# A change to a kernel

A Trainium2 kernel in raw Bass. Each change is traced through the code before it is run; then its result is given, and at the end why.

## The inputs

From the reference program:

~~~python
D_MODEL = 1024
BATCH = 1
SEQ = 128
DEPTH = 1
DEC_BATCH = 1
DEC_SEQ = 2048
PAST_LEN = 128
GRID_W = 64
N_DIR = 2
D_MIX = D_MODEL
NORM_EPS = 1e-6
D_LRU = D_MIX // 4
LRU_BLOCKS = 4
LRU_BW = D_LRU // LRU_BLOCKS
CONV_W = 4
LRU_C = 8.0
D_RW = 3 * D_MIX // 8
RW_HD = 64
RW_HEADS = D_RW // RW_HD
RW_R_W = 64
RW_R_A = 64
RW_R_G = 128
RW_GN_EPS = 64e-5
D_GLA = D_MIX - D_LRU - D_RW
GLA_HEADS = 4
GLA_DV = D_GLA // GLA_HEADS
GLA_DK = GLA_DV // 2
D_GLA_K = GLA_HEADS * GLA_DK
GLA_R = 16
GLA_TAU = 16.0
GLA_CHUNK = 64
RW_COLS = 3 * D_RW + 2 * RW_R_W + 2 * RW_R_A + RW_R_G
GLA_COLS = 2 * D_GLA_K + 2 * D_GLA + N_DIR * GLA_R
N_IN = 2 * D_LRU + RW_COLS + GLA_COLS
N_EXPERTS = 16
D_EXPERT = 1024
EC_FACTOR = 2
kernel_name = 'hybrid_lru_rwkv7_gla_ec_moe_diffusion_step'
~~~

The reference program's inputs, by name, type and shape:

~~~text
x_prompt: float32 [1, 128, 1024]
x_sample: float32 [1, 2048, 1024]
c: float32 [1, 1024]
state_lru: float32 [1, 1, 2, 256]
state_rwkv: float32 [1, 1, 2, 6, 64, 64]
state_gla: float32 [1, 1, 2, 4, 48, 96]
c_ctx: float32 [1024]
norm1_g: float32 [1, 1024]
norm2_g: float32 [1, 1024]
w_ada: float32 [1, 1024, 6144]
b_ada: float32 [1, 6144]
w_in: float32 [1, 1024, 3232]
lru_conv_w: float32 [1, 4, 256]
lru_conv_b: float32 [1, 256]
lru_wa: float32 [1, 2, 4, 64, 64]
lru_ba: float32 [1, 2, 256]
lru_wx: float32 [1, 2, 4, 64, 64]
lru_bx: float32 [1, 2, 256]
lru_lambda: float32 [1, 2, 256]
rw_mu: float32 [1, 2, 1536]
rw_w0: float32 [1, 2, 384]
rw_w2: float32 [1, 2, 64, 384]
rw_a0: float32 [1, 2, 384]
rw_a2: float32 [1, 2, 64, 384]
rw_g2: float32 [1, 128, 384]
rw_kk: float32 [1, 384]
rw_ka: float32 [1, 384]
rw_rk: float32 [1, 2, 6, 64]
rw_ln_w: float32 [1, 384]
rw_ln_b: float32 [1, 384]
gla_wg2: float32 [1, 2, 16, 192]
gla_bg: float32 [1, 2, 192]
gla_norm_w: float32 [1, 4, 96]
w_out: float32 [1, 1024, 1024]
w_router: float32 [1, 1024, 16]
w_gate: float32 [1, 16, 1024, 1024]
w_up: float32 [1, 16, 1024, 1024]
w_down: float32 [1, 16, 1024, 1024]
final_norm_g: float32 [1024]
~~~

## The kernel

This version passes the check below. Parts that the changes do not touch are left out, as marked.

~~~python
from contextlib import ExitStack
import numpy as np
import concourse.bass as bass
from concourse import mybir
F32 = mybir.dt.float32
F32R = mybir.dt.float32r
U32 = mybir.dt.uint32
ALU = mybir.AluOpType
ACT = mybir.ActivationFunctionType
AX = mybir.AxisListType
P = 128
D = 1024
KD = D // P
T_CTX, T_LAT = 128, 2048
T = T_CTX + T_LAT
# ... lines 16 to 18 left out
BANK = 512
# ... lines 20 to 22 left out
D_RW = RW_HEADS * RW_HD
GLA_HEADS, GLA_DK, GLA_DV = 4, 48, 96
D_GLA = GLA_HEADS * GLA_DV
# ... lines 26 to 31 left out
C = 64
NCH = T // C
NCH_CTX = T_CTX // C
LEVELS = 6
REC = 4 * C
N_EXP, D_EXP = 16, 1024
CAP_LAT, CAP_CTX = 2 * T_LAT // N_EXP, 2 * T_CTX // N_EXP
EPS = 1e-6
TOK_BLOCKS = [(b, min(BANK, T - b)) for b in range(0, T, BANK)]
class Stage:
# ... lines 42 to 50 left out
    def sb(self, name, shape, dt=F32):
        return self.stack.enter_context(self.nc.sbuf_tensor(f"{self.name}_{name}", shape, dt))
    def ps(self, name, shape=(P, BANK)):
        return self.stack.enter_context(self.nc.psum_tensor(f"{self.name}_{name}", list(shape), F32))
    def sem(self, name):
        self.sems[name] = self.nc.alloc_semaphore(name=f"{self.name}_{name}")
        return self.sems[name]
# ... lines 58 to 64 left out
        self.ident, self.g_row = st.sb("ident", [P, P]), st.sb("g", [P, D])
# ... lines 66 to 74 left out
def stage_modulation(nc, parts, c, c_ctx, w_ada, b_ada):
    NB, RING = MOD_FIRST // BANK, 4
    GROUPS, GAP = KD // 2, P // 4
    ROWS = GAP * (GROUPS - 1) + 2
    assert GROUPS == 4
    assert MOD_FIRST == 2 * D and NB == 4
    with Stage(nc, "mod") as st:
# ... lines 82 to 84 left out
        ones, picks = st.sb("ones", [ROWS, 2, P]), st.sb("picks", [ROWS, 2])
        acc, spread = [st.ps(f"acc{u}") for u in range(2)], [st.ps(f"spread{u}") for u in range(4)]
        cvec_in, bias_in, silu_done, ones_done = (st.sem(n) for n in ("cvec_in", "bias_in", "silu_done", "ones_done"))
        w_in = [st.sem(f"w_in{r}") for r in range(RING)]
        half_done, biased, spread_mm = st.sem("half_done"), st.sem("biased"), st.sem("spread_mm")
# ... lines 90 to 95 left out
        with st.block() as block:
# ... lines 97 to 122 left out
            def _(pe):
                def spread_out(b):
# ... lines 125 to 177 left out
        for j, step in enumerate(steps):
# ... lines 179 to 182 left out
    for at in range(2 * first):
# ... lines 184 to 188 left out
    for at in range(2 * last, tiles + behind):
# ... lines 190 to 206 left out
def project_norm(nc, parts, w_in, hT, vt):
    TILES = T // P
    with Stage(nc, "norm") as st:
        ident, scale_row, shift_row, x, x_in = parts.ident, parts.scale_row, parts.shift_row, parts.x, parts.x_in
# ... lines 211 to 344 left out
GREC = 4 * C
# ... lines 346 to 353 left out
def project_and_prepare(nc, a, hT, mods, proj, lact, mixT, rec, v_rows, decay, gate, bonus, vt, grec):
    NB = len(MIX_BLOCKS)
    UNITS = len(MIX_COLS) * NB
    W = MIX_BLOCKS[0][1]
# ... lines 358 to 383 left out
    with Stage(nc, "mix") as st:
# ... lines 385 to 389 left out
        ps = [st.ps(f"ps{b}") for b in range(4)]
# ... lines 391 to 401 left out
        ident, keep = at(P), at(BANK)
        shared = top
        ones = at(P)
# ... lines 405 to 538 left out
        with st.block() as block:
# ... lines 540 to 967 left out
            def _(act):
# ... lines 969 to 1025 left out
                def gates_out(b):
                    tn = MIX_BLOCKS[b][1]
                    for i in range(HP):
# ... lines 1029 to 1031 left out
                        act.copy(gat[i][:, 0:tn], ps[i][:, 0:tn]).then_inc(gate_out, 1)
# ... lines 1033 to 1048 left out
                def low_rank_out(m, d):
# ... lines 1050 to 1057 left out
                    act.activation(sg[d][:, 0:tn], ps[0][:, 0:tn], ACT.Sigmoid, bias=par[:, i, 4 + d:5 + d]).then_inc(sig_ready, 1)
                    act.wait_ge(a2_mm, 2 * m + d + 1)
                    act.activation(av[d][:, 0:tn], ps[1][:, 0:tn], ACT.Sigmoid, bias=par[:, i, 6 + d:7 + d]).then_inc(a_ready, 1)
                def key_norm_out(m):
# ... lines 1062 to 1067 left out
                    act.activation(rn[:, 0:tn], ps[3][:, 0:tn], ACT.Ln, bias=par[:, 0, 9:10]).then_inc(ln_done, 1)
                    act.wait_ge(ln_done, m + 1)
                    act.activation(rn[:, 0:tn], rn[:, 0:tn], ACT.Exp, scale=-0.5).then_inc(rn_ready, 1)
                def values_out(m):
# ... lines 1072 to 1074 left out
                    act.copy(vts[0:tn, :, :].rearrange("p x c -> p (x c)"), ps[3][0:tn, :]).then_inc(v_out, 1)
# ... lines 1076 to 1082 left out
                def totals(m, d):
# ... lines 1084 to 1089 left out
                    end = 0 if d else C - 1
                    act.copy(total[:, d, 0:tn // C].unsqueeze(2), in_chunks(sg[d][:, 0:tn])[:, :, end:end + 1]).then_inc(tot_done, 1)
                def turn_gd():
                    act.wait_ge(gd_in, 16)
                    act.copy(gd[0:2 * GLA_R, 0:T_CTX], qk_out[0:2 * GLA_R, 0:T_CTX]).then_inc(gd_turned, 1)
                    act.copy(gd[0:2 * GLA_R, T_CTX:T].rearrange("p (c r) -> p c r", r=GRID_H), column_major(qk_out[0:2 * GLA_R, :])).then_inc(gd_turned, 1)
                def gla_keys(x, part):
                    s = GLA_DK ** -0.5 if x % 2 == 0 else 1.0
                    if part == 0:
# ... lines 1099 to 1103 left out
                        act.activation(qk_out[:, 0:T_CTX], qk[:, 0:T_CTX], ACT.Copy, scale=s).then_inc(qk_copied, 1)
                    else:
                        act.activation(qk_out[:, T_CTX:T].rearrange("p (c r) -> p c r", r=GRID_H), column_major(qk), ACT.Copy, scale=s).then_inc(qk_copied, 1)
                def gla_magnitudes(g):
                    j, tn, u = g // GNB, GLA_BLOCKS[g % GNB][1], g % 2
                    act.wait_ge(gpar_in, 16 * 8)
                    for d in range(2):
# ... lines 1111 to 1113 left out
                        act.activation(gab[u][d][:, 0:tn], ps[2 * u + d][:, 0:tn], ACT.Abs, bias=gb[:, d, j:j + 1]).then_inc(absd, 1)
# ... lines 1115 to 1181 left out
            def _(dve):
                def keep_low(ct):
# ... lines 1184 to 1187 left out
                    dve.tensor_tensor(wlo[ct % 2][:, :, 0:width], raw[:, :, 0:width], whi[ct % 2][:, :, 0:width], ALU.subtract).then_inc(low, 1)
# ... lines 1189 to 1204 left out
                def modulation_out(q):
                    dve.wait_ge(mod_mm, q + 1)
                    dve.wait_ge(mod_b_in[q % 2], 16 * (q // 2 + 1))
                    dve.tensor_tensor(mod_row[q % 2][0:2, :], ps[q % 2][0:2, :], mod_row[q % 2][0:2, :], ALU.add).then_inc(mod_done, 1)
                def softplus():
                    e, y, y2, s, neg, pos = (soft_t[:, x, :] for x in (1, 0, 2, 3, 4, 5))
                    k = 0
                    def step(ins):
                        nonlocal k
                        k += 1
                        ins.then_inc(soft, 1)
                        dve.wait_ge(soft, k)
# ... lines 1217 to 1264 left out
                def lru_scan(q):
# ... lines 1266 to 1272 left out
                    if t0:
                        runs = [(0, tn, state if d else hid0[:, t0 - 1:t0])]
                        if d == 0:
                            dve.wait_ge(lru_end, q)
                    else:
                        runs = [(0, T_CTX, 0.0), (T_CTX, tn, carry[:, 0:1] if d else state)]
# ... lines 1279 to 1281 left out
                    if d == 0:
                        last.then_inc(lru_end, 1)
                        if t0 == 0:
                            dve.wait_ge(lru_end, q + 1)
                            dve.tensor_copy(ends[:, 0, i:i + 1], hid0[:, T_CTX - 1:T_CTX]).then_inc(ended, 1)
# ... lines 1287 to 1335 left out
                def sums(m):
# ... lines 1337 to 1342 left out
                    for d in range(2):
                        dve.wait_ge(cum_ready, 2 * m + d + 1)
                        dve.tensor_tensor(ebm[d][:, 0:tn], cum[d][:, 0:tn], sg[d][:, 0:tn], ALU.subtract).then_inc(arg_ready, 1)
                def bonus_value(m):
# ... lines 1347 to 1350 left out
                    dve.tensor_tensor(v, ps[2][:, 0:tn], v, ALU.mult).then_inc(bonus_out, 1)
# ... lines 1352 to 1397 left out
                def gla_bias(g):
                    j, tn, u = g // GNB, GLA_BLOCKS[g % GNB][1], g % 2
                    for d in range(2):
# ... lines 1401 to 1403 left out
                        dve.tensor_scalar(gx[u][d][:, 0:tn], ps[2 * u + d][:, 0:tn], gb[:, d, j:j + 1], 0.0, ALU.add, ALU.min).then_inc(biased, 1)
                def gla_sums(g):
                    tn, u = GLA_BLOCKS[g % GNB][1], g % 2
                    for d in range(2):
                        dve.wait_ge(lnd, 2 * g + d + 1)
                        dve.wait_ge(biased, 2 * g + d + 1)
                        dve.tensor_tensor(gx[u][d][:, 0:tn], gx[u][d][:, 0:tn], gab[u][d][:, 0:tn], ALU.subtract).then_inc(la_done, 1)
# ... lines 1411 to 1416 left out
                for n in range(SLOTS):
# ... lines 1418 to 1456 left out
                    if m is not None:
                        sums(m)
# ... lines 1459 to 1465 left out
                    if n == GLA_AT + 2:
                        zero_gla()
                    g = item(n, GLA_AT + 5, GLA_STEP, GLA_N)
                    if g is not None:
                        gla_sums(g)
                    g = item(n, GLA_AT + 4, GLA_STEP, GLA_N)
                    if g is not None:
                        gla_bias(g)
# ... lines 1474 to 1480 stand in the diff
    NL = LEVELS - 1
    NB = 3
# ... lines 1483 to 1489 stand in the diff
    with Stage(nc, "scn") as st:
        con = st.sb("con", [P, W])
        per_d = 2 * C + LEVELS * C
        later = [con[:, g * per_d:g * per_d + C] for g in range(G)]
        upto = [con[:, g * per_d + C:g * per_d + 2 * C] for g in range(G)]
        m_lev = [con[:, g * per_d + 2 * C:(g + 1) * per_d].rearrange("p (l s) -> p l s", l=LEVELS) for g in range(G)]
        eye = con[:, G * per_d:G * per_d + C]
        plain = [st.sb(f"plain{u}", [P, G * UN, REC]) for u in range(NB)]
        SV = [st.sb(f"SV{u}", [P, G, UN, 2, C]) for u in range(NB)]
        Vc = [st.sb(f"Vc{u}", [P, G, UN, C]) for u in range(NB)]
        LM = [[st.sb(f"LM{g}{u}", [P, UN, LEVELS, C]) for g in range(G)] for u in range(2)]
        Ti, Ui = ([[st.sb(f"{x}{g}{u}", [P, UN, C]) for g in range(G)] for u in range(2)] for x in ("T", "U"))
        Ys, KR, Xs, Sd = ([st.sb(f"{x}{g}", [P, UN, C]) for g in range(G)] for x in ("Ys", "KR", "X", "Sd"))
# ... lines 1503 to 1508 left out
        gcon = st.sb("gcon", [P, WG])
# ... lines 1510 to 1514 left out
        QF, KF = ([st.sb(f"{x}{g}", [P, LEVELS, GN, C]) for g in range(G)] for x in ("QF", "KF"))
# ... lines 1516 to 1520 left out
        bank = [st.ps(f"b{b}") for b in range(8)]
# ... lines 1522 to 1537 left out
        con_in, rec_in, grec_in, plain_in = st.sem("con_in"), rings("rec_in"), rings("grec_in"), rings("plain_in")
# ... lines 1539 to 1550 left out
        att_a, att_b, masked, folded, att_sum, go_mm, go_done, gs_done = (each(n) for n in (
# ... lines 1552 to 1566 left out
        with st.block() as block:
            @block.sync
            def _(sp):
                def load(c):
# ... lines 1571 to 1575 left out
                    for g in range(G):
                        rows = slice(at[g] * C, at[g] * C + C)
                        for j in range(GN):
                            sp.dma_start(grc[u][:, g, j, :].rearrange("p (f t) -> p f t", t=C), grec[j, :, :, rows]).then_inc(grec_in[u], 16)
                    for g in range(G):
                        rows = slice(at[g] * C, at[g] * C + C)
                        sp.dma_start(SV[u][HIGH, g, :, :, :].rearrange("t j h v -> t (j h v)"), v_rows[rows, :]).then_inc(rec_in[u], 16)
                        for h in range(2):
                            sp.dma_start(Vc[u][HALVES[h], g, :, :], v_rows[rows, :].rearrange("t (j h v) -> h t j v", h=2, j=UN)[h]).then_inc(rec_in[u], 16)
                            sp.dma_start(gv[u][HALVES[h], g, :, :], vt[rows, :].rearrange("t (j h x) -> h t j x", h=2, j=GN)[h]).then_inc(grec_in[u], 16)
                def store(c):
                    u, at = c % 2, reached(c)
                    for g in range(G):
                        rows = gla_o[g, at[g] * C:at[g] * C + C, :]
                        sp.wait_ge(con_in, 48)
# ... lines 1591 to 1593 left out
                    for g in range(G):
                        rows = o[g, at[g] * C:at[g] * C + C, :]
                        sp.wait_ge(con_in, 48)
# ... lines 1597 to 1636 left out
            def _(pool):
                pool.wait_ge(con_in, 48)
                def differences(g, c):
# ... lines 1640 to 1649 left out
                    end = C - 1 if g == 0 else 0
                    pool.tensor_tensor(Dd[g][:, LEVELS + 1, :, :], b, b[:, :, end:end + 1].to_broadcast([P, GN, C]), ALU.subtract).then_inc(diffs[g], 1)
                def decayed(g, c):
# ... lines 1653 to 1657 left out
                    pool.tensor_tensor(qe[g][:, :, :], q, f[:, LEVELS, :, :], ALU.mult).then_inc(qk_done[g], 1)
                    pool.tensor_tensor(KF[g][:, :, :, :], k.unsqueeze(1).to_broadcast([P, LEVELS, GN, C]), f[:, 0:LEVELS, :, :], ALU.mult).then_inc(kf_done[g], 1)
                    pool.tensor_tensor(QF[g][:, :, :, :], q.unsqueeze(1).to_broadcast([P, LEVELS, GN, C]), f[:, 0:LEVELS, :, :], ALU.mult).then_inc(qf_done[g], 1)
                def faded(g, c):
# ... lines 1662 to 1667 left out
                    pool.tensor_tensor(Sd[g][:, :, :], Ss[segment(c)][g][:, :, :], total[:, g, :, at:at + 1].to_broadcast([P, UN, C]), ALU.mult).then_inc(s_faded[g], 1)
# ... lines 1669 to 1681 left out
            def _(act):
                act.dma_start(con[:, :], consts_d).then_inc(con_in, 16)
                act.dma_start(gcon[:, :], gla_consts_d[:, 0:WG]).then_inc(con_in, 16)
                act.dma_start(total[:, :, :, :], decay).then_inc(con_in, 16)
                act.wait_ge(con_in, 48)
                def magnitudes(g, c):
# ... lines 1688 to 1690 left out
                    act.activation(Dd[g][:, LEVELS, :, :], grc[u][:, g, :, (2 + g) * C:(3 + g) * C], ACT.Copy).then_inc(slot6[g], 1)
# ... lines 1692 to 1757 left out
            def _(pe):
                pe.wait_ge(con_in, 48)
# ... lines 1760 to 1857 left out
                def old_state_out(g, c):
                    u, S = c % NB, Ss[segment(c)]
                    pe.wait_ge(masked[g], c + 1)
# ... lines 1861 to 1897 left out
                def gla_added(g, c):
                    u = c % NB
                    pe.wait_ge(kT_done[g], c + 1)
                    pe.wait_ge(masked[g], c + 1)
# ... lines 1902 to 1967 left out
            def _(dve):
# ... lines 1969 to 1972 left out
                dve.wait_ge(con_in, 48)
# ... lines 1974 to 2012 left out
                def attention_summed(g, c):
                    n = c + 1
                    dve.wait_ge(masked[g], n)
# ... lines 2016 to 2020 left out
                def gla_state(g, c):
                    dve.wait_ge(go_mm[g], c + 1)
                    end, gS = C - 1 if g == 0 else 0, gSs[segment(c)]
# ... lines 2024 to 2090 left out
class MixParts:
# ... lines 2092 to 2095 left out
        self.ident, self.rw_par, self.gl_par = st.sb("ident", [P, P]), st.sb("rw_par", [P, 2, self.UN]), st.sb("gl_par", [P, self.UN])
# ... lines 2097 to 2105 left out
    def load_params(self, sp):
        ln_w, ln_b, norm_w, _, _, _, w_router, ident_d = self.sources
        sp.dma_start(self.ident[:, :], ident_d).then_inc(self.par_in, 16)
# ... lines 2109 to 2114 left out
    def load_rows(self, sp):
        mods, norm2_g = self.sources[4:6]
        load_modulated_norm(sp, self.rows_in, (self.g_row, self.scale_row, self.shift_row), mods, norm2_g, 4, 3)
        for v in range(2):
            sp.dma_start(self.res_row[:, v, :], mods[v:v + 1, 2 * D:3 * D].to_broadcast([P, D])).then_inc(self.rows_in, 16)
# ... lines 2120 to 2126 left out
def stage_mix_out(nc, parts, rw_o, bonus, gate, gla_o, proj, x_prompt, x_sample, mixT, y, h2, probs_lat, probs_ctx):
# ... lines 2128 to 2136 left out
    with Stage(nc, "out") as st:
        ident, rw_par, gl_par, wr, w_raw = parts.ident, parts.rw_par, parts.gl_par, parts.wr, parts.w_raw
# ... lines 2139 to 2183 left out
        with st.block() as block:
            @block.sync
            def _(sp):
# ... lines 2187 to 2228 left out
                sp.dma_start(probs_lat, pT[:, T_CTX:T]).then_inc(stored, 16)
                sp.dma_start(probs_ctx, pT[:, 0:T_CTX]).then_inc(stored, 16)
# ... lines 2231 to 2255 left out
            def _(pe):
# ... lines 2257 to 2270 left out
                def product(t, u):
# ... lines 2272 to 2274 left out
                    for half in range(2):
                        cols = slice(half * BANK, (half + 1) * BANK)
                        if t:
                            pe.wait_ge(left, 2 * (t - 1) + half + 1)
# ... lines 2279 to 2299 left out
                def turn_probs(t, u):
# ... lines 2301 to 2303 left out
                    pe.transpose(ps_p[0:N_EXP, 0:P], pe_exp[u][:, :], ident[:, :]).then_inc(prob_mm, 1)
                each_slot((2, product), (4, route), (3, turn), (0, turn_heads), (6, turn_probs))
            @block.scalar
            def _(act):
# ... lines 2308 to 2363 left out
                def exponential(t, u):
# ... lines 2365 to 2367 left out
                    act.activation(pe_exp[u][:, :], ps_l[:, 0:N_EXP], ACT.Exp, bias=ss[u][:, 5:6], accum_out=ss[u][:, 6:7]).then_inc(expd, 1)
# ... lines 2369 to 2371 left out
            def _(dve):
                def rw_spread(u, k):
                    return rw_stat[u][:, k, :].unsqueeze(2).to_broadcast([P, RW_HEADS, RW_HD])
                def split_w(q):
                    cols = slice(q * PW, (q + 1) * PW)
                    dve.wait_ge(w_high, q + 1)
                    dve.tensor_tensor(wo[1][:, :, cols], w_raw[q % 2][:, :, :], wo[0][:, :, cols], ALU.subtract).then_inc(w_low, 1)
# ... lines 2379 to 2391 left out
                def residual(t, u):
# ... lines 2393 to 2395 left out
                    for half in range(2):
                        cols = slice(half * BANK, (half + 1) * BANK)
                        dve.wait_ge(mixed, 2 * t + half + 1)
                        dve.tensor_tensor(y1[u][:, cols], ps_o[half][:, :], res_row[:, min(t, 1), cols], ALU.mult).then_inc(left, 1)
                    dve.wait_ge(left, 2 * (t + 1))
                    dve.wait_ge(x_in[u], 16 * (t // 2 + 1))
                    dve.tensor_tensor(y1[u][:, :], y1[u][:, :], x[u][:, :], ALU.add).then_inc(res_done, 1)
                def rw_centre(t, u):
                    rs = rw_stat[u]
                    dve.wait_ge(rw_both[u], 16 * (t // 2 + 1))
                    dve.reduce_sum(rs[:, 0, :], rw_heads(rw_of[u][:, :]), AX.X).then_inc(rw_mean, 1)
# ... lines 2407 to 2411 left out
                    dve.tensor_tensor(rw_heads(rw_cen[u][:, :]), rw_heads(rw_of[u][:, :]), rw_spread(u, 0), ALU.subtract).then_inc(rw_centred, 1)
# ... lines 2413 to 2423 left out
                def variances(t, u):
                    rs, gs = rw_stat[u], gl_stat[u]
                    dve.wait_ge(rw_squared, t + 1)
                    dve.reduce_sum(rs[:, 1, :], rw_heads(rw_ob[u][:, :]), AX.X).then_inc(rw_var, 1)
# ... lines 2428 to 2430 left out
                    dve.reduce_sum(gs[:, 1, :], gl_heads(gl_ob[u][:, :]), AX.X).then_inc(gl_var, 1)
# ... lines 2432 to 2446 left out
                def heads_normed(t, u):
# ... lines 2448 to 2455 left out
                    dve.tensor_tensor(gl_heads(gl_of[u][:, :]), gl_heads(gl_of[u][:, :]), gs[:, 3, :].unsqueeze(2).to_broadcast([P, GLA_HEADS, GLA_DV]), ALU.mult).then_inc(gl_normed, 1)
                def low(t, u):
                    dve.wait_ge(m_high, t + 1)
                    dve.tensor_tensor(m[u][1][:, :, :], m_raw[u][:, :, :], m[u][0][:, :, :], ALU.subtract).then_inc(m_low, 1)
                def top_logit(t, u):
                    dve.wait_ge(logits, t + 1)
                    dve.reduce_max(ss[u][:, 4:5], ps_l[:, 0:N_EXP], AX.X).then_inc(top, 1)
# ... lines 2463 to 2469 left out
                def keep_probs(t, u):
                    dve.wait_ge(prob_mm, t + 1)
                    dve.tensor_copy(pT[:, rows(t)], ps_p[0:N_EXP, 0:P]).then_inc(prob_out, 1)
# ... lines 2473 to 2476 left out
class Parts:
    BLOCKS = [(0, P), (P, P), (CAP_LAT, CAP_CTX)]
# ... lines 2479 to 2482 left out
    def __init__(self, st, w_gate, w_up, w_down):
        assert self.COUNT % self.RAW == 0 and self.COUNT % self.RING == 0
        self.sources = (w_gate, w_up, w_down)
        self.ident = st.sb("ident", [P, P])
        self.rows, self.gates = st.sb("rows_all", [P, 3, N_EXP], U32), st.sb("ctx_gates", [P, N_EXP])
        self.sel = st.sb("sel", [P, N_EXP, 2, 2], U32)
# ... lines 2489 to 2494 left out
        w_gate, w_up, w_down = self.sources
        src, q = (w_down, k - self.GU) if k >= self.GU else ((w_gate, w_up)[k % 2], k // 2)
        return src[0, bass.ds(e, 1)].squeeze(0).rearrange("(k p) n -> p k n", p=P)[:, :, q * self.PW:(q + 1) * self.PW]
    def count(self, e, k, ring):
        return e * (self.COUNT // ring) + k // ring + 1
def stage_route(nc, parts, probs_lat, probs_ctx, con_d, ident_d, sorted_d, picked, c, c_ctx, w_ada, b_ada, mods):
    RUNS, RUN = P // N_EXP, T_LAT // (P // N_EXP)
    assert RUN == CAP_LAT and RUNS == 8
# ... lines 2503 to 2530 stand in the diff
            @block.sync
            def _(sp):
                sp.dma_start(work[:, :], probs_lat.rearrange("e (s t) -> (e s) t", s=RUNS)).then_inc(lat_in, 16)
                sp.dma_start(cwork[:, :], probs_ctx).then_inc(ctx_in, 16)
                sp.dma_start(con[:, :], con_d).then_inc(con_in, 16)
                sp.dma_start(ident[:, :], ident_d).then_inc(con_in, 16)
                sp.dma_start(cvec[:, 0, :], c_ctx.rearrange("(p k) -> p k", k=KD)).then_inc(cvec_in, 16)
                sp.dma_start(cvec[:, 1, :], c[0].rearrange("(p k) -> p k", k=KD)).then_inc(cvec_in, 16)
                sp.dma_start(res[:, :], b_ada[:, MOD_LAST:6 * D].to_broadcast([2, D])).then_inc(res_in, 16)
# ... lines 2540 to 2544 left out
                sp.wait_ge(found, 3 * NL8)
                sp.dma_start(sorted_d, val[:, :]).then_inc(sorted_out, 16)
                sp.wait_ge(sorted_out, 16)
                sp.dma_start(flat(runs), sorted_d.rearrange("(e s) t -> e (s t)", s=RUNS)).then_inc(sorted_in, 16)
                sp.wait_ge(paired, 4)
                sp.dma_start(picked.rearrange("(p t) x -> p (t x)", t=RUN), pair[:, :, :].rearrange("p t x -> p (t x)")).then_inc(picked_out, 16)
                sp.wait_ge(biased, 2)
                sp.dma_start(mods[:, MOD_LAST:6 * D], res[:, :]).then_inc(res_stored, 16)
# ... lines 2553 to 2559 stand in the diff
            @block.scalar
            def _(act):
                act.wait_ge(cvec_in, 32)
                act.activation(sil[:, :, :], cvec[:, :, :].rearrange("p v k -> p k v"), ACT.Silu).then_inc(silu_done, 1)
                for k in range(parts.EARLY):
                    act.wait_ge(parts.raw_in[k], 16)
                    act.copy(parts.w[k][0][:, :, :], parts.raw[k][:, :, :]).then_inc(parts.hi_done[k], 1)
            @block.vector
            def _(dve):
# ... lines 2569 to 2574 left out
                def pairs():
                    dve.wait_ge(con_in, 32)
                    dve.tensor_copy(rowf[:, :], idx[:, :]).then_inc(paired, 1)
                    dve.wait_ge(paired, 1)
                    dve.tensor_scalar(rowf[:, :], rowf[:, :], first_row, None, ALU.add).then_inc(paired, 1)
                    dve.wait_ge(paired, 2)
                    dve.tensor_copy(pair[:, :, 0], rowf[:, :]).then_inc(paired, 1)
                    dve.tensor_copy(pair[:, :, 1].bitcast(F32), val[:, :]).then_inc(paired, 1)
                def context():
# ... lines 2584 to 2590 stand in the diff
                        nonlocal k
                        k += n
                        dve.wait_ge(merged, k)
                    dve.wait_ge(sorted_in, 16)
                    src, u = runs, 0
                    for lists in (4, 2, 1):
                        dst = half[u][:, 0:lists, :]
                        dve.tensor_tensor(dst, src[:, 0:2 * lists:2, :], src[:, 1:2 * lists:2, ::-1], ALU.max).then_inc(merged, 1)
                        done(1)
                        if lists == 1:
                            break
                        gap = RUN // 2
                        while gap:
                            x, y = (flat(half[v][:, 0:lists, :]).rearrange("p (g o k) -> p g o k", o=2, k=gap) for v in (u, 1 - u))
                            dve.tensor_tensor(y[:, :, 0, :], x[:, :, 0, :], x[:, :, 1, :], ALU.max).then_inc(merged, 1)
                            dve.tensor_tensor(y[:, :, 1, :], x[:, :, 0, :], x[:, :, 1, :], ALU.min).then_inc(merged, 1)
                            done(2)
                            u, gap = 1 - u, gap // 2
# ... lines 2609 to 2641 stand in the diff
                for n in range(NL8):
                    eight(work[:, :], val[:, 8 * n:8 * n + 8], idx[:, 8 * n:8 * n + 8], found, n)
                pairs()
                context()
                dve.wait_ge(res_in, 16)
                for u in range(2):
                    cols = slice(u * BANK, (u + 1) * BANK)
# ... lines 2649 to 2661 stand in the diff
                for u in range(2):
                    pe.wait_ge(w_in[u], 16)
                    for k in range(KD):
                        mm = pe.matmul(ps_m[u][0:2, :], sil[:, k, :], w[u][:, k, :], start=k == 0, stop=k == KD - 1)
                    mm.then_inc(product, 1)
# ... lines 2667 to 2676 stand in the diff
                                in_offset=bass.IndirectOffsetOnAxis(ap=parts.rows[0:P, b, e:e + 1], axis=0)).then_inc(parts.sel_in[e % 2], 16)
def stage_experts(nc, parts, h2, y, mods, picked, final_g, y_prompt, y_sample):
    blocks = parts.BLOCKS
    N_SLOT = CAP_LAT + CAP_CTX
    KE = D_EXP // P
    GU, PARTS, RAW, RING = parts.GU, parts.COUNT, parts.RAW, parts.RING
    part_source, part_count = parts.source, parts.count
    ident, rows_all, ctx_gates, sel, raw, w = parts.ident, parts.rows, parts.gates, parts.sel, parts.raw, parts.w
    raw_in, hi_done, lo_done, used, sel_in = parts.raw_in, parts.hi_done, parts.lo_done, parts.used, parts.sel_in
    assert KD == KE
    TILES, HELD = T // P, 9
    E1, E2 = N_EXP - 2, N_EXP - 1
    LATE1, LATE2 = TILES, TILES + len(blocks)
    BATCHES = ((0, 4), (4, HELD), (HELD, TILES), (LATE1, LATE2), (LATE2, LATE2 + len(blocks)))
    with Stage(nc, "moe") as st:
# ... lines 2692 to 2696 left out
        ps_g, ps_u, ps_o, ps_t = ([st.ps(f"{n}{b}") for b in range(2)] for n in ("g", "u", "o", "t"))
# ... lines 2698 to 2713 left out
        def late(which, b):
            n, x = blocks[b][1], len(blocks) * which + b
# ... lines 2716 to 2726 left out
        with st.block() as block:
            @block.sync
            def _(sp):
                for v in range(2):
                    sp.dma_start(res_row[:, v, :], mods[v:v + 1, 5 * D:6 * D].to_broadcast([P, D])).then_inc(par_in, 16)
                def body(e, more):
                    for k in range(PARTS):
# ... lines 2734 to 2737 left out
                        if k == 0 and is_expert(e, E1):
                            sp.dma_start(f_row[:, :], final_g.unsqueeze(0).to_broadcast([P, D])).then_inc(f_row_in, 16)
# ... lines 2740 to 2877 left out
            def _(act):
# ... lines 2879 to 2891 left out
                def square_late(which, b):
                    n, at = blocks[b][1], (LATE1, LATE2)[which] + b
                    act.wait_ge(f_squared, at)
                    if which:
                        act.wait_ge(f_added, len(blocks) + b + 1)
# ... lines 2897 to 2966 left out
            def _(dve):
                def split(e, k):
                    dve.wait_ge(hi_done[k % RING], part_count(e, k, RING))
                    dve.tensor_tensor(w[k % RING][1][:, :, :], raw[k % RAW][:, :, :], w[k % RING][0][:, :, :], ALU.subtract).then_inc(lo_done[k % RING], 1)
                def x_low(e, k):
                    dve.wait_ge(x_hi[k % 2], KD // 2 * e + k // 2 + 1)
                    dve.tensor_tensor(xT[1][:, k, :], ps_g[k % 2][:, 0:N_SLOT], xT[0][:, k, :], ALU.subtract).then_inc(x_lo[k % 2], 1)
                def scale(e, i):
# ... lines 2975 to 2977 left out
                    if i == 0 and is_expert(e, E2):
                        dve.wait_ge(turned, KD * N_EXP)
# ... lines 2980 to 3007 left out
                def output_rows():
                    for u in range(2):
                        dve.wait_ge(sel_in[u], 32 * N_EXP // 2)
                    dve.tensor_copy(out_rowf[:, :, :], sel[:, E1:N_EXP, :, 0]).then_inc(out_indexed, 1)
                    dve.wait_ge(out_indexed, 1)
                    dve.tensor_scalar(out_rowf[:, :, :], out_rowf[:, :, :], float(-T_CTX), None, ALU.add).then_inc(out_indexed, 1)
# ... lines 3014 to 3053 left out
                def body(e, more):
                    for q in range(GU // 2):
# ... lines 3056 to 3066 left out
                        for f in (2 * q, 2 * q + 1):
                            dve.wait_ge(hid_hi, KE * e + f + 1)
                            dve.tensor_tensor(hid[1][:, f, :], act_in[:, f % 2, :], hid[0][:, f, :], ALU.subtract).then_inc(hid_lo, 1)
# ... lines 3070 to 3084 left out
                scale(N_EXP - 1, KD - 1)
                for u in range(2):
                    dve.wait_ge(scaled[u], KD // 2 * N_EXP)
                for b in range(len(blocks)):
                    add_late(b, KD - 2, KD)
                inverse_roots(3)
                for b in range(len(blocks)):
# ... lines 3092 to 3094 left out
                for b in range(len(blocks)):
                    norm_late(1, b)
def build_program(nc, a):
    def scratch(name, shape, dt=F32):
        return nc.dram_tensor(name, list(shape), dt, kind="Internal").ap()
    mods, proj, mixT = scratch("mods", (2, 6 * D)), scratch("proj", (N_IN, T)), scratch("mixT", (D, T))
    rec, gate, bonus = scratch("rec", (2, P, NCH, D_RW // P, REC)), scratch("gate", (D_RW, T)), scratch("bonus", (D_RW, T))
    decay = scratch("decay", (P, 2, D_RW // P, NCH))
    o_rw, o_gla = scratch("o_rw", (2, T, D_RW)), scratch("o_gla", (2, T, D_GLA))
    v_rows, lact = scratch("v_rows", (T, D_RW)), scratch("lact", (2, P, T))
    vt, grec = scratch("vt", (T, D_GLA)), scratch("grec", (GLA_HEADS // 2, P, GREC // C, T))
    y, h2 = scratch("y", (T, D)), scratch("h2", (T, D))
    probs_lat, probs_ctx, sorted_d = scratch("probs_lat", (N_EXP, T_LAT)), scratch("probs_ctx", (N_EXP, T_CTX)), scratch("sorted", (P, CAP_LAT))
    picked = scratch("picked", (P * CAP_LAT, 2), U32)
    stage_mixers(nc, a, mods, proj, lact, mixT, rec, v_rows, decay, gate, bonus, vt, grec)
# ... lines 3110 to 3116 stand in the diff
        stage_route(nc, parts, probs_lat, probs_ctx, a["gla_con"][:, 2 * (LEVELS + 1) * C:], a["ident"], sorted_d, picked,
                    a["c"], a["c_ctx"], a["w_ada"], a["b_ada"], mods)
        stage_experts(nc, parts, h2, y, mods, picked, a["final_norm_g"], a["y_prompt"], a["y_sample"])
_OUTS = [("y_prompt", (1, T_CTX, D)), ("y_sample", (1, T_LAT, D)), ("new_lru", (1, 1, 2, D_LRU)),
         ("new_rwkv", (1, 1, 2, RW_HEADS, RW_HD, RW_HD)), ("new_gla", (1, 1, 2, GLA_HEADS, GLA_DK, GLA_DV))]
def kernel(**inputs):
    import concourse.bacc as _bacc
    from concourse.bass_utils import run_bass_kernel_spmd as _run
    nc = _bacc.Bacc("TRN2", target_bir_lowering=False, num_devices=1)
    constants = {"ident": np.eye(P, dtype=np.float32), "rwkv_con": rwkv_constants(), "gla_con": gla_constants(),
                 "head_ones": np.kron(np.eye(2), np.ones((RW_HD, RW_HD))).astype(np.float32)}
    arrays, aps = {}, {}
    for name, value in {**inputs, **constants}.items():
        value = np.ascontiguousarray(value)
        arrays[f"in_{name}"] = value
        aps[name] = nc.dram_tensor(f"in_{name}", value.shape, mybir.dt.from_np(value.dtype), kind="ExternalInput").ap()
    for name, shape in _OUTS:
        aps[name] = nc.dram_tensor(f"out_{name}", list(shape), F32, kind="ExternalOutput").ap()
# ... lines 3135 to 3137 left out
~~~

## The check

Each version is built for the chip and then run in the instruction-level simulator with its race detector on. The run must end, and the outputs must be finite and agree with the reference within bounds. A version can fail by a data race, a semaphore race, a deadlock, NaN or inf, wrong values, a read of memory that it has not written, or a refusal by the build. The simulator fills memory that was never written with NaN and refuses most reads of bytes that still belong to an earlier tile.

## Change 1, to the kernel above

~~~diff
--- before.py
+++ after.py
@@ -1474,7 +1474,10 @@
 def gla_constants():
     parts = [np.concatenate([m, m], 0) for d in range(2) for m in [j.T for j in joins(d)] + [np.eye(C)]]
     p = np.arange(P)[:, None]
-    places = [np.tile(np.arange(CAP_LAT), (P, 1)), T_CTX + CAP_LAT * (p % (T_LAT // CAP_LAT)), T_LAT * p]
+    q, runs = p.T, T_LAT // CAP_LAT
+    same = p // runs == q // runs
+    places = [np.tile(np.arange(CAP_LAT), (P, 1)), T_CTX + CAP_LAT * (p % runs), p // runs == np.arange(N_EXP),
+              same & (p <= q), same & (p < q), same] + [T_LAT * np.arange(N_EXP) + b * P + p for b in range(2)]
     return np.concatenate(parts + places, 1).astype(np.float32)
 def stage_scans(nc, parts, rec, decay, v_rows, consts_d, state_in, new_state, o, grec, vt, gla_consts_d, gla_state_in, gla_new_state, gla_o):
     G, UN, GN = 2, 3, 2
@@ -1483,7 +1486,7 @@
     W = rwkv_constants().shape[1]
     NS = LEVELS + 2
     NA = LEVELS + 1
-    WG = gla_constants().shape[1]
+    WG = 2 * (LEVELS + 1) * C
     CA = 4
     HALVES = (slice(0, 64), slice(64, 128))
     LOW, HIGH = HALVES
@@ -2503,28 +2506,32 @@
     NC8, NL8 = CAP_CTX // 8, CAP_LAT // 8
     with Stage(nc, "rte") as st:
         ident, gT, rT, blocks = parts.ident, parts.gates, parts.rows, parts.BLOCKS
-        con = st.sb("con", [P, RUN + 2])
+        con = st.sb("con", [P, RUN + 1 + N_EXP + 3 * P + 2 * N_EXP])
         work, val, rowf = st.sb("work", [P, RUN]), st.sb("val", [P, RUN]), st.sb("rowf", [P, RUN])
         idx, pair = st.sb("idx", [P, RUN], U32), st.sb("pair", [P, RUN, 2], U32)
         cwork, cval, cidx = st.sb("cwork", [N_EXP, T_CTX]), st.sb("cval", [N_EXP, CAP_CTX]), st.sb("cidx", [N_EXP, CAP_CTX], U32)
-        runs, mask = st.sb("runs", [N_EXP, RUNS, RUN]), st.sb("mask", [N_EXP, RUNS, RUN])
+        runs, mask = st.sb("runs", [N_EXP, RUNS, RUN]), st.sb("mask", [P, 2, RUN])
         half = [st.sb(f"half{x}", [N_EXP, RUNS // 2, RUN]) for x in range(2)]
-        at = st.sb("at", [N_EXP, CAP_LAT + CAP_CTX])
-        step_at = st.sb("step_at", [N_EXP, RUNS, RUN])
-        ones, above, equal, above_to, equal_to, end, begin, skip = (st.sb(n, [N_EXP, RUNS]) for n in (
-            "ones", "above", "equal", "above_to", "equal_to", "end", "begin", "skip"))
-        least, left = st.sb("least", [N_EXP, 1]), st.sb("left", [N_EXP, 1])
+        at_ctx, spread = st.sb("at_ctx", [N_EXP, CAP_CTX]), st.sb("spread", [N_EXP, P])
+        least, of_run, limit = st.sb("least", [N_EXP, 1]), st.sb("of_run", [P, N_EXP]), st.sb("limit", [P, 1])
+        count, left, bounds, skip = st.sb("count", [P, 2]), st.sb("left", [P, 1]), st.sb("bounds", [P, 2]), st.sb("skip", [P, 1])
+        above, step_at, row_at = st.sb("above", [P, 2]), st.sb("step_at", [P, RUN]), st.sb("row_at", [P, 2 * N_EXP])
         cvec, sil = st.sb("cvec", [P, 2, KD]), st.sb("sil", [P, KD, 2])
         w = [st.sb(f"w{u}", [P, KD, BANK]) for u in range(2)]
         res = st.sb("res", [2, D])
         ps_g, ps_r, ps_m = st.ps("g"), st.ps("r"), [st.ps(f"m{u}") for u in range(2)]
-        lat_in, con_in, ctx_in, found, cfound, paired, sorted_out, sorted_in, picked_out, merged, counted, placed = (st.sem(n) for n in (
-            "lat_in", "con_in", "ctx_in", "found", "cfound", "paired", "sorted_out", "sorted_in", "picked_out", "merged", "counted", "placed"))
-        turned_g, turned_r, out_done, summed = (st.sem(n) for n in ("turned_g", "turned_r", "out_done", "summed"))
+        ps_x, ps_c, ps_k = st.ps("x"), st.ps("c"), st.ps("k")
+        lat_in, con_in, ctx_in, found, cfound, paired, sorted_out, sorted_in, picked_out, merged = (st.sem(n) for n in (
+            "lat_in", "con_in", "ctx_in", "found", "cfound", "paired", "sorted_out", "sorted_in", "picked_out", "merged"))
+        spread_out, spread_mm, limited, masked, counted, counts_mm, bounded, stepped, placed_ctx, rowed = (st.sem(n) for n in (
+            "spread_out", "spread_mm", "limited", "masked", "counted", "counts_mm", "bounded", "stepped", "placed_ctx", "rowed"))
+        turned_g, turned_c, steps_mm, out_done = (st.sem(n) for n in ("turned_g", "turned_c", "steps_mm", "out_done"))
         cvec_in, res_in, silu_done, product, biased, res_stored = (st.sem(n) for n in (
             "cvec_in", "res_in", "silu_done", "product", "biased", "res_stored"))
         w_in = st.sem2("w_in")
-        order, first_row, first_at = con[:, 0:RUN], con[:, RUN:RUN + 1], con[:, RUN + 1:RUN + 2]
+        order, first_row, of_expert = con[:, 0:RUN], con[:, RUN:RUN + 1], con[:, RUN + 1:RUN + 1 + N_EXP]
+        up_to, below, same = (con[:, RUN + 1 + N_EXP + x * P:RUN + 1 + N_EXP + (x + 1) * P] for x in range(3))
+        first_rows = con[:, RUN + 1 + N_EXP + 3 * P:]
         def flat(ap):
             return ap.rearrange("p s t -> p (s t)")
         with st.block() as block:
@@ -2553,7 +2560,7 @@
                 sp.wait_ge(res_stored, 16)
             @block.gpsimd
             def _(pool):
-                pool.wait_ge(out_done, 6)
+                pool.wait_ge(out_done, 5)
                 pool.wait_ge(picked_out, 16)
                 for e in range(2):
                     pick(pool, parts, picked, e)
@@ -2584,7 +2591,7 @@
                     dve.wait_ge(ctx_in, 16)
                     for n in range(NC8):
                         eight(cwork[:, :], cval[:, 8 * n:8 * n + 8], cidx[:, 8 * n:8 * n + 8], cfound, n)
-                    dve.tensor_copy(at[:, CAP_LAT:], cidx[:, :]).then_inc(placed, 1)
+                    dve.tensor_copy(at_ctx[:, :], cidx[:, :]).then_inc(placed_ctx, 1)
                 def merge():
                     k = 0
                     def done(n):
@@ -2609,33 +2616,27 @@
                         src, u = half[u], 1 - u
                     dve.tensor_reduce(least[:, :], half[u][:, 0, :], AX.X, ALU.min).then_inc(merged, 1)
                     done(1)
+                def limits():
+                    dve.tensor_copy(spread[:, :], least[:, 0:1].to_broadcast([N_EXP, P])).then_inc(spread_out, 1)
+                    dve.wait_ge(spread_mm, 1)
+                    dve.tensor_tensor(of_run[:, :], ps_x[:, 0:N_EXP], of_expert, ALU.mult).then_inc(limited, 1)
+                    dve.wait_ge(limited, 1)
+                    dve.reduce_sum(limit[:, :], of_run[:, :], AX.X).then_inc(limited, 1)
+                    dve.wait_ge(limited, 2)
                 def places():
-                    k = 0
-                    def step(ins):
-                        nonlocal k
-                        k += 1
-                        ins.then_inc(counted, 1)
-                        dve.wait_ge(counted, k)
-                    step(dve.memset(ones[:, :], 1.0))
-                    step(dve.memset(begin[:, :], 0.0))
-                    for op, count, to in ((ALU.is_gt, above, above_to), (ALU.is_equal, equal, equal_to)):
-                        step(dve.tensor_scalar(flat(mask), flat(runs), least[:, 0:1], None, op))
-                        step(dve.tensor_reduce(count[:, :], mask[:, :, :], AX.X, ALU.add))
-                        step(dve.tensor_tensor_scan(to[:, :], ones[:, :], count[:, :], 0.0, ALU.mult, ALU.add))
-                    step(dve.tensor_scalar(left[:, :], above_to[:, RUNS - 1:RUNS], -1.0, float(CAP_LAT), ALU.mult, ALU.add))
-                    step(dve.scalar_tensor_tensor(end[:, :], equal_to[:, :], left[:, 0:1], above_to[:, :], ALU.min, ALU.add))
-                    step(dve.tensor_copy(begin[:, 1:RUNS], end[:, 0:RUNS - 1]))
-                    step(dve.scalar_tensor_tensor(skip[:, :], begin[:, :], float(RUN), end[:, :], ALU.add, ALU.subtract))
-                    dve.wait_ge(con_in, 32)
-                    slots = order[0:N_EXP, :]
-                    dve.tensor_scalar(step_at[:, RUNS - 1, :], slots, first_at[0:N_EXP, :], None, ALU.add).then_inc(counted, 1)
-                    for s in range(RUNS - 1):
-                        dve.tensor_scalar(step_at[:, s, :], slots, end[:, s:s + 1], skip[:, s:s + 1], ALU.is_ge, ALU.mult).then_inc(counted, 1)
-                    dve.wait_ge(counted, k + RUNS)
-                    for n in (4, 2):
-                        dve.tensor_tensor(step_at[:, 0:n, :], step_at[:, 0:n, :], step_at[:, n:2 * n, :], ALU.add).then_inc(summed, 1)
-                        dve.wait_ge(summed, 3 - n // 2)
-                    dve.tensor_tensor(at[:, 0:CAP_LAT], step_at[:, 0, :], step_at[:, 1, :], ALU.add).then_inc(placed, 1)
+                    for x, op in enumerate((ALU.is_gt, ALU.is_equal)):
+                        dve.tensor_scalar(mask[:, x, :], val[:, :], limit[:, 0:1], None, op).then_inc(masked, 1)
+                    dve.wait_ge(masked, 2)
+                    dve.tensor_reduce(count[:, :], mask[:, :, :], AX.X, ALU.add).then_inc(counted, 1)
+                    dve.wait_ge(counts_mm, 1)
+                    dve.tensor_copy(above[:, :], ps_c[:, 0:3:2]).then_inc(bounded, 1)
+                    dve.tensor_scalar(left[:, :], ps_c[:, 4:5], -1.0, float(CAP_LAT), ALU.mult, ALU.add).then_inc(bounded, 1)
+                    dve.wait_ge(bounded, 2)
+                    dve.scalar_tensor_tensor(bounds[:, :], ps_c[:, 1:4:2], left[:, 0:1], above[:, :], ALU.min, ALU.add).then_inc(bounded, 1)
+                    dve.wait_ge(bounded, 3)
+                    dve.scalar_tensor_tensor(skip[:, :], bounds[:, 1:2], float(RUN), bounds[:, 0:1], ALU.add, ALU.subtract).then_inc(bounded, 1)
+                    dve.wait_ge(bounded, 4)
+                    dve.tensor_scalar(step_at[:, :], order, bounds[:, 0:1], skip[:, 0:1], ALU.is_ge, ALU.mult).then_inc(stepped, 1)
                 dve.memset(gT[:, :], 0.0).then_inc(out_done, 1)
                 dve.memset(rT[:, 2, :], 0).then_inc(out_done, 1)
                 dve.wait_ge(lat_in, 16)
@@ -2649,13 +2650,17 @@
                     dve.wait_ge(product, u + 1)
                     dve.tensor_tensor(res[:, cols], ps_m[u][0:2, :], res[:, cols], ALU.add).then_inc(biased, 1)
                 merge()
-                places()
                 dve.wait_ge(out_done, 2)
                 dve.wait_ge(turned_g, 1)
                 dve.tensor_copy(gT[0:CAP_CTX, :], ps_g[0:CAP_CTX, 0:N_EXP]).then_inc(out_done, 1)
-                dve.wait_ge(turned_r, 1)
-                for b, (s0, n) in enumerate(blocks):
-                    dve.tensor_copy(rT[0:n, b, :], ps_r[0:n, b * N_EXP:(b + 1) * N_EXP]).then_inc(out_done, 1)
+                dve.wait_ge(turned_c, 1)
+                dve.tensor_copy(rT[0:CAP_CTX, 2, :], ps_r[0:CAP_CTX, 0:N_EXP]).then_inc(out_done, 1)
+                limits()
+                places()
+                dve.wait_ge(steps_mm, 1)
+                dve.tensor_tensor(row_at[:, :], ps_k[:, 0:2 * N_EXP], first_rows, ALU.add).then_inc(rowed, 1)
+                dve.wait_ge(rowed, 1)
+                dve.tensor_copy(rT[:, 0:2, :], row_at[:, :].rearrange("p (b e) -> p b e", b=2)).then_inc(out_done, 1)
             @block.tensor
             def _(pe):
                 pe.wait_ge(silu_done, 1)
@@ -2667,10 +2672,18 @@
                 pe.wait_ge(con_in, 32)
                 pe.wait_ge(cfound, 3 * NC8)
                 pe.transpose(ps_g[0:CAP_CTX, 0:N_EXP], cval[:, :], ident[0:N_EXP, 0:N_EXP]).then_inc(turned_g, 1)
-                pe.wait_ge(placed, 2)
-                for b, (s0, n) in enumerate(blocks):
-                    mm = pe.transpose(ps_r[0:n, b * N_EXP:(b + 1) * N_EXP], at[:, s0:s0 + n], ident[0:N_EXP, 0:N_EXP])
-                mm.then_inc(turned_r, 1)
+                pe.wait_ge(placed_ctx, 1)
+                pe.transpose(ps_r[0:CAP_CTX, 0:N_EXP], at_ctx[:, :], ident[0:N_EXP, 0:N_EXP]).then_inc(turned_c, 1)
+                pe.wait_ge(spread_out, 1)
+                pe.transpose(ps_x[:, 0:N_EXP], spread[:, :], ident[0:N_EXP, 0:N_EXP]).then_inc(spread_mm, 1)
+                pe.wait_ge(counted, 1)
+                for x, sums in enumerate((up_to, below, same)):
+                    mm = pe.matmul(ps_c[:, 2 * x:2 * x + 2], sums, count[:, :], start=True, stop=True)
+                mm.then_inc(counts_mm, 1)
+                pe.wait_ge(stepped, 1)
+                for b in range(2):
+                    mm = pe.matmul(ps_k[:, b * N_EXP:(b + 1) * N_EXP], step_at[:, b * P:(b + 1) * P], of_expert, start=True, stop=True)
+                mm.then_inc(steps_mm, 1)
 def pick(pool, parts, picked, e):
     for b in range(2):
         pool.indirect_dma_start(out=parts.sel[0:P, e, b, :], out_offset=None, in_=picked,
@@ -3110,7 +3123,7 @@
     with Stage(nc, "mixp") as st:
         parts = MixParts(st, a["rw_ln_w"], a["rw_ln_b"], a["gla_norm_w"], a["w_out"], mods, a["norm2_g"], a["w_router"], a["ident"])
         stage_scans(nc, parts, rec, decay, v_rows, a["rwkv_con"], a["state_rwkv"], a["new_rwkv"], o_rw,
-                    grec, vt, a["gla_con"], a["state_gla"], a["new_gla"], o_gla)
+                    grec, vt, a["gla_con"][:, 0:2 * (LEVELS + 1) * C], a["state_gla"], a["new_gla"], o_gla)
         stage_mix_out(nc, parts, o_rw, bonus, gate, o_gla, proj, a["x_prompt"], a["x_sample"], mixT, y, h2, probs_lat, probs_ctx)
     with Stage(nc, "exp") as st:
         parts = Parts(st, a["w_gate"], a["w_up"], a["w_down"])
~~~

### Trace

1. Hunks, in order.
   - `gla_constants`: `places` grows to nine arrays (index vector, first row, expert membership, three 128x128 masks, two row-base blocks).
   - `stage_scans`: `WG` becomes `2 * (LEVELS + 1) * C`, sizing `gcon` and its load.
   - `stage_route` tiles: `con` is 689 columns; `mask` and `step_at` reshaped; `at`, `ones`, `begin` and similar removed; `spread`, `of_run`, `limit`, `bounds`, `row_at` and others added; PSUM `ps_x`, `ps_c`, `ps_k` added; semaphores renamed and added.
   - Pool waits `out_done` 5 instead of 6.
   - `context` writes `at_ctx`, incrementing `placed_ctx`.
   - `limits` is new and `places` rewritten across 128 partitions.
   - The DVE tail is reordered; `rT` gets two copies instead of three.
   - PE gains one transpose and five matmuls.
   - The call passes `gla_con[:, 0:896]`.

2. Constant widths. `2 * 7 * 64` = 896, the offset at which the route stage already cut. New tail: 256 + 1 + 16 + 3*128 + 2*16 = 689. The tile: `RUN + 1 + N_EXP + 3 * P + 2 * N_EXP` = 256+1+16+384+32 = 689. `p` is (128,1) and `q` is (1,128), so `same` is (128,128); `p // runs == np.arange(N_EXP)` is (128,16); `T_LAT * np.arange(N_EXP) + b * P + p` is (128,16). Booleans concatenate with floats and are cast to float32. Slices: `order` 0:256, `first_row` 256:257, `of_expert` 257:273, masks 273:657, `first_rows` 657:689. Order and widths agree.

3. Is `gcon` short for the scans? `gcon` is [P, 896], filled from `gla_consts_d[:, 0:WG]` on an argument 896 wide. The columns dropped are the route tail. Its uses are in left-out lines; the printed lines show the first 896 columns unmoved.

4. Memory. PSUM in route: g, r, m0, m1, x, c, k, seven banks. The enclosing `exp` stage must hold none, since `stage_experts` opens eight inside it. Seven fit. SBUF: `mask` falls from 8192 to 2048 bytes per partition and `step_at` from 8192 to 1024; `con` grows by 1724 and the new tiles are small. The total shrinks. Route semaphores go from 24 to 32. The Trainium skill's overview gives 256 per core; the live total is not formable from the printed lines, but the growth is eight.

5. `out_done`: memset `gT` 1, memset `rT[:, 2, :]` 2, copy of `gT` 3, context rows 4, lat rows 5. Pool waits 5, so all have completed. The copy over `rT[0:16, 2, :]` follows `dve.wait_ge(out_done, 2)`, which orders it after the memset.

6. Deadlock between DVE and PE? PE: two products, `con_in` 32, `cfound` 3*2 = 6, transpose to `ps_g` with `turned_g`, wait `placed_ctx` 1, transpose to `ps_r` with `turned_c`, wait `spread_out`. DVE: `context()` supplies `cfound` and `placed_ctx` before the bias and merge, then waits `turned_g` and `turned_c`, then issues `spread`. PE needs nothing from `limits` before `turned_c`. Afterwards the engines alternate: `spread_out`→`spread_mm`, `counted`→`counts_mm`, `stepped`→`steps_mm`. Every wait has its increment earlier on the other queue. No cycle.

7. `limits`. `least` is complete through `done(1)` at the end of `merge`. `spread` is [16,128] with row e all `least[e]`. The transpose gives `ps_x[p, e] = least[e]` on 128 partitions. `of_expert` was awaited by DVE in `pairs()` (`con_in` 32). The product keeps column p//8, and `reduce_sum` adds fifteen zeros, so `limit[p] = least[p//8]`. Could rounding break the later `is_equal`? The skill's PSUM page says transposes write the input dtype uncast; multiplying by 1 and adding zeros is exact. The `limited` waits at 1 and 2 cover the reads after writes on one engine.

8. `places`, counts. Partition p = 8e+s holds run s of expert e, from `"e (s t) -> (e s) t"`. `val` is already read by `pairs()`, and `sorted_d` is its source for `runs`, so values match bit for bit. `masked` 2 precedes the reduce. `count[:, 0]` is above, `count[:, 1]` equal, each at most 256.

9. Matmul orientation. Output is `lhsT.T @ rhs`, so `out[q] = sum_p sums[p,q] * count[p]`. `up_to` has p<=q: inclusive prefix. `below` is exclusive and `same` the total. Columns: 0 above to, 1 equal to, 2 above before, 3 equal before, 4 above total, 5 equal total. Does the second `start=True` spoil the first columns? It clears bits over the bank, not data, and each group is a single matmul on its own columns, so nothing accumulates later. Integer counts are exact in fp32. `counts_mm` sits on the last matmul; the skill's TensorE page states that MATMULs complete in program order, so all six columns are ready.

10. Bounds. `ps_c[:, 0:3:2]` gives columns 0 and 2; `ps_c[:, 1:4:2]` gives 1 and 3. Thus `bounds[:, 0]` = min(equal to, left) + above to = end, and `bounds[:, 1]` = begin. `left` = 256 - column 4. The `scalar_tensor_tensor` has one PSUM tensor input and one SBUF input, legal for VectorE. `bounded` reaches 2, 3, 4 with a wait before each dependent use. `skip` = begin + 256 - end.

11. Does including the last run add a wrong term? The old code summed seven runs. For s = 7, end = above total + min(equal total, left) = 256, because `least` is the 256th value and enough equals exist. `order >= 256` is false for slots 0..255, so the term is zero. For s = 0, begin = 0 + min(0, left) = 0. A middle slot in run 3: the added terms telescope to 3*256 - begin_3, so the row is 2048e + 768 + slot - begin_3, as `picked` is laid out.

12. Final rows. `ps_k[m, 16b+e]` = sum over p of `step_at[p, 128b+m] * of_expert[p, e]`, with K=128, M=128, N=16. `first_rows[m, 16b+e]` = 2048e + 128b + m. The sum reaches at most 32767, exact in fp32 and in the U32 copy. The view `"p (b e) -> p b e"` matches `rT[:, 0:2, :]`. `steps_mm` orders the PSUM read and `rowed` the copy. Each block's matmul starts its own columns, as in step 9.

13. Engine conflicts. Could PE write `ps_r` or `ps_x` while DVE reads `ps_g`? Those are different tensors of one bank each. DVE reads `ps_x`, `ps_c` and `ps_k` only after their last writer, and PE does not write them again. All DVE operands begin at partition 0, so no pair of SBUF inputs starts in different quadrants. No new tile is reused, so there is no write-after-read.

14. Context rows. `at_ctx` [16,16] takes `cidx`, transposes into `ps_r[0:16, 0:16]`, and is copied to `rT[0:16, 2, :]` after `turned_c`. Remaining partitions hold zero from the memset. Removed `placed`, `summed`, `turned_r` and `first_at` have no printed user left.

15. Weighing: no fault was met. The riskiest new access is DVE reading all of `ps_c` behind a single increment, closed by `mm.then_inc(counts_mm, 1)` on the last in-order matmul; the riskiest value is `limit`, closed by the exact transpose and one-hot sum. The residue lies in unseen lines that use `gcon` or the semaphore budget. The forecast is a pass.

Verdict before the run: it passes the check (chance of passing: 92 in 100).

### Result

The version passed the check. It also gave the right result on a Trainium2 chip.

## Why change 1 passed

A near version deadlocked:

~~~text
DeadlockException: Deadlock detected!
simulate(): machine quiescent with 5 timeline(s) still parked — deadlock:
  The program has branches, so an instruction said to be still to come may never run.
  Core 0: PL is stuck at I-35807 (EventSemaphore, just before kernel.py:2689): rte_out_done (Sem140) is 5 and must be >= 6. Everything found on this core that adds to it has run; DVE I-36103 (TensorCopy, kernel.py:2663) is the last in program order.
[cut]
~~~

From that version to this one:

~~~diff
--- before.py
+++ after.py
@@ -2561,5 +2561,5 @@
             @block.gpsimd
             def _(pool):
-                pool.wait_ge(out_done, 6)
+                pool.wait_ge(out_done, 5)
                 pool.wait_ge(picked_out, 16)
                 for e in range(2):
~~~

The change replaces three per-block copies into `rT` by two, so the total that gates the picks had to change with it. The DVE's increments of `out_done` are the memset of `gT` (1), the memset of `rT[:, 2, :]` (2), the copy into `gT` (3), the copy into `rT[0:CAP_CTX, 2, :]` (4) and the copy into `rT[:, 0:2, :]` (5). The line `pool.wait_ge(out_done, 5)` asks for that total, so `pick` starts only once the row numbers are written.

The near version keeps `pool.wait_ge(out_done, 6)`. Its message says that `rte_out_done` is 5 and must be >= 6, that everything found on the core that adds to it has run, and that a DVE TensorCopy is the last in program order. In the printed code that is likely the copy into `rT[:, 0:2, :]`. No sixth increment exists, so Pool parks for ever. The rule comes from the code and the message: a wait must not exceed what its increments can sum to.

The replaced arithmetic holds as well. `ps_c` carries prefix, exclusive prefix and total, read after `counts_mm` on the last matmul; the Trainium skill's TensorE page says that matmuls complete in program order.

The trace in hindsight. The forecast was right. Step 5 decided it: it lists the five increments and matches them to the wait of 5, the exact point where the near version hangs. Step 6 added that DVE and PE form no cycle. Step 1 is wrong in two counts. One is "PE gains one transpose": the three per-block transposes give way to one of `at_ctx` and one of `spread`, so PE issues three transposes where it issued four. The other is "`places` grows to nine arrays". The list has eight: three, then three masks, then two row bases, as step 1's own parenthesis shows. The verdict does not rest on either. Step 3 rested on left-out uses of `gcon`, and step 4 could not form the live semaphore total; the simulator pass and the correct chip run settle both for this version.

To carry over. When a change merges or splits the instructions that increment a semaphore, list every remaining increment of it and compare the sum with each wait, including waits on another engine's queue.
